# A change to a kernel

A Trainium2 kernel in raw Bass. Each change is traced through the code before it is run; then its result is given, and at the end why.

## The inputs

From the reference program:

~~~python
D_MODEL = 2048
BATCH = 1
SEQ = 256
DEPTH = 1
DEC_BATCH = 8
DEC_SEQ = 8
PAST_LEN = 2048
PAGE_SIZE = 128
E_A = D_MODEL // 2
HA = 4
DA = E_A // HA
CHUNK = 128
HB = 4
E_B = D_MODEL // 2
DV = E_B // HB
DK = DV // 2
K_B = HB * DK
GATE_RANK = 16
GATE_TAU = 16.0
GLA_CHUNK = 16
PLE_DIM = 256
EPS = 1e-6
SPLIT_SIZES = (E_A, E_A, E_A, K_B, K_B, E_B, E_B, GATE_RANK, D_MODEL, D_MODEL)
N_IN = sum(SPLIT_SIZES)
kernel_name = "hybrid_gmlp_gla_gated_merge_step"
_drawn_inputs = setup_inputs
def setup_inputs(seed: int = 0) -> dict:
    key = jax.random.key(seed)
    ks = jax.random.split(key, 20)
    f32 = jnp.float32
    nrm = lambda k, shape, scale: jax.random.normal(k, shape, f32) * scale
    return {
        "x_prompt": nrm(ks[0], (BATCH, SEQ, D_MODEL), 1.0),
        "x_sample": nrm(ks[1], (DEC_BATCH, DEC_SEQ, D_MODEL), 1.0),
        "p_prompt": nrm(ks[2], (DEPTH, BATCH, SEQ, PLE_DIM), 1.0),
        "p_sample": nrm(ks[3], (DEPTH, DEC_BATCH, DEC_SEQ, PLE_DIM), 1.0),
        "state_gla": nrm(ks[4], (DEPTH, DEC_BATCH, HB, DK, DV), 0.5),
        "g_pre": 1.0 + nrm(ks[5], (DEPTH, D_MODEL), 0.05),
        "w_in": nrm(ks[6], (DEPTH, D_MODEL, N_IN), D_MODEL ** -0.5),
        "g_v": 1.0 + nrm(ks[7], (DEPTH, E_A), 0.05),
        "w_s": nrm(ks[8], (DEPTH, HA, CHUNK, CHUNK), CHUNK ** -0.5),
        "b_s": 1.0 + nrm(ks[9], (DEPTH, HA, CHUNK), 0.1),
        "w_a2": nrm(ks[10], (DEPTH, GATE_RANK, K_B), GATE_RANK ** -0.5),
        "b_a": nrm(ks[11], (DEPTH, K_B), 0.1),
        "g_o": 1.0 + nrm(ks[12], (DEPTH, HB, DV), 0.05),
        "w_pa": nrm(ks[13], (DEPTH, E_A, D_MODEL), E_A ** -0.5),
        "w_pb": nrm(ks[14], (DEPTH, E_B, D_MODEL), E_B ** -0.5),
        "w_o": nrm(ks[15], (DEPTH, D_MODEL, D_MODEL), D_MODEL ** -0.5),
        "g_post": 1.0 + nrm(ks[16], (DEPTH, D_MODEL), 0.05),
        "w_pg": nrm(ks[17], (DEPTH, D_MODEL, D_MODEL), D_MODEL ** -0.5),
        "w_pe": nrm(ks[18], (DEPTH, PLE_DIM, D_MODEL), PLE_DIM ** -0.5),
    }
def setup_inputs(seed=0):
    import zlib
    import numpy as np
    out = dict(_drawn_inputs(seed))
    spreads = {}
    factors = {}
    for name, (base, spread) in spreads.items():
        noise = np.random.default_rng([zlib.crc32(name.encode()), seed]).standard_normal(out[name].shape)
        drawn = base * np.exp(spread * noise) if base else spread * noise
        out[name] = __import__('jax').numpy.asarray(drawn.astype(out[name].dtype))
    for name, factor in factors.items():
        out[name] = (out[name] * factor).astype(out[name].dtype)
    return out
~~~

## The kernel

This version passes the check below. Parts that the changes do not touch are left out, as marked.

~~~python
from contextlib import ExitStack, contextmanager
import concourse.bass as bass
import numpy as np
from concourse import mybir
F32, F32R, I32 = mybir.dt.float32, mybir.dt.float32r, mybir.dt.int32
ACT = mybir.ActivationFunctionType
ALU = mybir.AluOpType
P = 128
D = 2048
SEQ, CHUNK = 256, 128
DEC_B, DEC_L = 8, 8
DEC = DEC_B * DEC_L
T = SEQ + DEC
EA = EB = D // 2
HA, HB = 4, 4
WAVE = 4
DV, DK = EB // HB, EB // HB // 2
RANK, TAU, EPS = 16, 16.0, 1e-6
PLE = 256
KX = D // P
KE = EA // P
# ... lines 22 to 27 left out
S_Q = S_K + HB
S_V = S_Q + HB
S_ZB = S_V + KE
S_VA = S_ZB + KE
# ... lines 32 to 39 left out
C_GPRE, C_GV, C_GO, C_BA, C_GPOST, C_PARAMS = 0, KX, KX + KE, KX + 2 * KE, KX + 2 * KE + HB, 2 * KX + 2 * KE + HB
# ... lines 41 to 56 left out
def repeat(eng, n, per):
    starts = {t: t.value for t in per}
    with eng.Fori(0, n) as i:
        for t, by in per.items():
            t.base, t.k = starts[t] + by * i, 0
        yield i
        for t, by in per.items():
            assert t.k == by, (t.sem, t.k, by)
    for t, by in per.items():
        t.base, t.k = starts[t] + by * n, 0
def build(nc, A, O):
    ctx = ExitStack()
    with ctx:
# ... lines 70 to 73 left out
        KB = 1024
# ... lines 75 to 78 left out
        def at(name, off, shape, dtype=F32):
            assert off + int(np.prod(shape[1:])) * 4 <= total, name
            return nc.alloc_sbuf_tensor_at(name, shape, dtype, offset=start + off)
        W0, XG0, M0, Y0, X0, C0 = 0, 48 * KB, 88 * KB, 128 * KB, 168 * KB, 188 * KB
# ... lines 83 to 86 left out
        xhi = at("x_hi", XG0, [P, KX, T], F32R)
        xlo = at("x_lo", XG0 + 20 * KB, [P, KX, T], F32R)
# ... lines 89 to 119 left out
        q_x = at("q_among_zeros", M0 + 7 * slot, [P, HB, DEC_B, BLK])
        oq = at("o_old_states", M0 + 5 * slot + 2 * TB, [P, DEC_B // GRP, DV])
        za_gate = at("za_gate", M0, [P, KE, T])
        va_t = at("va_tokens", Y0 + 28 * KB, [P, 2, EA])
        wb = at("w_s_dec_rows", Y0 + 21 * KB, [P, DEC_L + 1, KE, DEC_L])
        sp_part = at("spatial_dec_part", Y0 + 15 * KB, [P, KE, DEC])
        ws_0 = at("w_s_t_0", M0 + 7 * slot, [P, HA, CHUNK])
        cv = at("v_new", M0 + 7 * slot + 2 * KB, [P, KE, DEC])
        v_sq = at("v_sq", M0 + 5 * slot, [P, T])
        v_sum = at("v_sum", M0 + 5 * slot + TB, [P, T])
        r_o = at("r_o", M0 + 6 * slot, [P, HB, SEQ])
        r_heads = at("r_heads", M0 + 39 * KB, [P, SEQ])
        mhi = at("m_hi", M0, [P, KX, T], F32R)
        mlo = at("m_lo", M0 + 20 * KB, [P, KX, T], F32R)
        vx_t = at("v_stacked_rows", Y0, [P, DEC_B, DV], F32R)
        kx_t = at("k_stacked_rows", Y0 + 8 * KB, [P, DEC_B, DK], F32R)
        v_ts = at("v_tokens_dec", Y0 + 12 * KB, [DEC, EB])
        att_s = at("att_dec", Y0 + 16 * KB, [DEC, HB, DEC])
        st = at("state", Y0 + 17 * KB, [P, KE, DK])
        v_t = at("v_tokens", Y0 + 20 * KB, [P, 2, EB])
        v_hi = at("v_tokens_hi", M0 + 12 * KB, [P, KE, 2, P], F32R)
        v_lo = at("v_tokens_lo", Y0 + 20 * KB, [P, 2, EB], F32R)
        ak = at("att_and_kd", Y0 + 28 * KB, [P, 2, HB, SEQ + DK])
        ak_hi_0 = at("att_and_kd_hi_0", M0, [P, HB, SEQ + DK], F32R)
        ak_hi_1 = [at(f"att_and_kd_hi_1{n}", o, [P, HB // 2, P + DK], F32R) for n, o in enumerate((Y0 + 18 * KB, M0 + 28 * KB))]
        AK_PARTS = ((0, 0, HB, ak_hi_0), (1, 0, HB // 2, ak_hi_1[0]), (1, HB // 2, HB, ak_hi_1[1]))
        ak_lo = at("att_and_kd_lo", Y0 + 28 * KB, [P, 2, HB, SEQ + DK], F32R)
        wr_raw = at("w_alr_raw", Y0 + 23 * KB, [P, KX, BLK])
        wr = at("w_alr_scaled", Y0 + 25 * KB, [P, KX, BLK])
        places = [at(f"state_dec{n}", o, [P, HB, DV]) for n, o in
                  enumerate((M0 + 4 * slot, M0, M0 + 4 * KB, Y0 + 17 * KB, Y0 + 24 * KB, M0 + 6 * slot))]
        s0 = [places[n] for n in (0, 1, 2, 4, 3, 5, 0, 4)]
        o_sq = at("o_sq", M0 + 8 * KB, [P, 2, SEQ])
        o_sum = at("o_sum", Y0 + 36 * KB, [P, HB, SEQ])
        yhi = [at(n, Y0 + o * KB, [P, KE, T], F32R) for n, o in (("ya_hi", 0), ("yb_hi", 20))]
# ... lines 155 to 160 stand in the diff
        zb_gate = at("zb_gate", X0 + 10 * KB, [P, KE, T])
        mo_sb = at("mo", X0, [P, KX, T])
        off = C0
        small = {}
        for name, shape in (("params", [P, C_PARAMS]), ("consts", [P, C_CONSTS]), ("w_s_t", [P, HA, CHUNK]),
                            ("b_s_sb", [P, HA, CHUNK]), ("decays", [P, HB, 2 * NBLK + 8]),
                            ("r_tok", [P, T]), ("tmp", [P, 4, T]), ("sig", [P, 2, T]), ("warm", [P, 8])):
            if name == "tmp":
                last_parts = at("last_squares_parts", off + 2 * TB, [P, 2, T], F32R)
            small[name] = at(name, off, shape)
            off += -(-int(np.prod(shape[1:])) * 4 // 32) * 32
        ones_r = at("ones_r", off, [P, P], F32R)
        par, con, wst, bs = (small[n] for n in ("params", "consts", "w_s_t", "b_s_sb"))
        decays, r_tok, tmp, sig = (small[n] for n in ("decays", "r_tok", "tmp", "sig"))
        ident, ones = con[:, C_ID:C_ID + P], con[:, C_ONE:C_ONE + P]
        def col(c, i):
            return par[:, c + i:c + i + 1]
        def new_tokens(x):
            return x[:, :, SEQ:T].rearrange("p h (b t) -> p b h t", t=DEC_L)
        bank = [ctx.enter_context(nc.psum_tensor(f"bank{b}", [P, 512], F32)) for b in range(8)]
        VT_STEPS = {S_V + 5: (0, 4), S_V + 7: (4, 2), S_ZB: (6, 2), S_ZB + 2: (8, 8), S_ZB + 5: (16, 8), S_ZB + 6: (24, 8)}
        KT_STEPS = {S_ZB + 3: (0, 8), S_ZB + 4: (8, 8)}
        OP_BANKS = (0, 2, 3, 4, 5, 6, 7, 1)
        PE_BANKS = ((4, 5, 6, 7), (0, 1, 2, 3), (4, 5, 6, 7), (0, 1, 2, 3))
        VAT_STEPS = (0, 0, 0, 0, 4, 4, 4, 4, 0, 3, 5, 5, 3)
        R_VA, R_OS = 2 * DEC, 2 * DEC + 2
        OT_STEPS = {5: (0, 6), 6: (6, 4), 7: (10, 6)}
        D64, D128, DDEC = NBLK, NBLK + 4, NBLK + 5
        PG_BANKS = (4, 5, 6, 7)
        SP_BANKS = (2, 3, 5, 6, 7, 4, 2, 3)
# ... lines 191 to 193 left out
        x_first, w_first = sem("x_first_loaded"), sem("w_first_loaded")
        x_third, w_third = sem("x_third_loaded"), sem("w_third_loaded")
        hi_half, lo_half = sem("w_half_hi"), sem("w_half_lo")
        par_loaded, consts_loaded, alrw_loaded = sem("par_loaded"), sem("consts_loaded"), sem("alrw_loaded")
# ... lines 198 to 231 left out
        oq_done, oq_copied = sem("o_old_states_done"), sem("o_old_states_copied")
        kv_done, st_ready = sem("kv_done"), sem("st_ready")
        o_turned, os_squared = sem("o_turned"), sem("o_samples_squared")
        vs_split, o_summed = sem("va_squares_split"), sem("o_summed")
        ws_masked = sem("ws_masked")
        va_normed, vat_ready = sem("va_normed"), sem("vat_ready")
        ws_scaled = sem("ws_scaled")
        wb_loaded, sp_dec_ready = sem("w_s_dec_rows_loaded"), sem("sp_dec_ready")
        samples_gated = sem("samples_gated")
        sp_done, sp_read = sem("sp_done"), sem("sp_read")
        s0_loaded = [sem(f"s0_loaded{b}") for b in range(DEC_B)]
        s0_stored = [sem(f"s0_stored{b}") for b in range(DEC_B)]
        st_stored, cv_stored = sem("st_stored"), sem("cv_stored")
        sig_done = sem("sig_done")
        gate_ready = sem("gate_ready")
        branch_gated = sem("branch_gated")
        yb_full = sem("yb_full")
        y_full, y_rounded, y_split = sem("y_full"), sem("y_rounded"), sem("y_split")
        m_full, m_rounded, m_split = sem("m_full"), sem("m_rounded"), sem("m_split")
        p_loaded, p_rounded, p_split = sem("p_loaded"), sem("p_rounded"), sem("p_split")
        xr_loaded = [sem(f"xr_loaded{c}") for c in range(4)]
        pe_read, last_kept, last_done = sem("pe_read"), sem("last_kept"), sem("last_done")
        sum_last, hn_ready, h_full, h_rounded, h_split = sem("sum_last"), sem("hn_ready"), sem("h_full"), sem("h_rounded"), sem("h_split")
        out_ready, out_stored = sem("out_ready"), sem("out_stored")
        dve_own, act_own, pool_own = sem("dve_own"), sem("act_own"), sem("pool_own")
        r_rows = nc.dram_tensor("r_rows", (HB, SEQ), F32, kind="Internal").ap()
        v_rows = nc.dram_tensor("v_rows", (DEC_B, 2, 2, DEC_L, EB), F32, kind="Internal").ap()
        k_rows = nc.dram_tensor("k_rows", (DEC_B, 2, 2, DEC_L, HB * DK), F32, kind="Internal").ap()
        block = ctx.enter_context(nc.Block())
        @block.sync
        def _(sp):
            def load_x(c):
                sp.dma_start(x_sb[:, XB * c:XB * c + XB, :], A["x_t"][:, XB * c:XB * c + XB, :])\
# ... lines 265 to 271 stand in the diff
                half = slice(WAVE * (k % 2), WAVE * (k % 2) + WAVE)
                sp.dma_start(x_sb[:, k:k + 1, :], A["x_t"][:, k:k + 1, :]).then_inc(x_third if k == 2 else x_loaded[1], 16)
                sp.dma_start(raw[:, 1, half], A["w_units"][1][:, half]).then_inc(w_third if k == 2 else raw_loaded[1], 16)
            for c in range(2, 4):
                load_x(c)
                load_unit(c)
            for c in range(4, XC):
                load_x(c)
            sp.dma_start(wr_raw[:], A["w_alr"]).then_inc(alrw_loaded, 16)
            for u in range(4, 8):
                sp.wait_ge(lo_ready, u - 3)
                load_unit(u)
                if u == 5:
                    for dst, name in ((con, "consts"), (wa2, "w_a2_rows"), (wst, "w_s_t"), (bs, "b_s_rows")):
                        sp.dma_start(dst[:], A[name]).then_inc(consts_loaded, 16)
            def store_part(part, twin):
                sp.dma_start(v_rows[:, twin, part], v_parts[:, part, :].bitcast(F32)).then_inc(rows_stored, 16)
                sp.dma_start(k_rows[:, part, twin], k_parts[:, part, :].bitcast(F32)).then_inc(rows_stored, 16)
            def load_rows(h):
                rows = slice(BLK * h, BLK * h + BLK)
                sp.dma_start(vx_t[rows, :, :].bitcast(F32), v_rows[:, :, :, :, DV * h:DV * h + DV]
                             .rearrange("b m n t v -> (m n t) b v")).then_inc(rows_loaded, 16)
                sp.dma_start(kx_t[rows, :, :].bitcast(F32), k_rows[:, :, :, :, DK * h:DK * h + DK]
                             .rearrange("b m n t v -> (m n t) b v")).then_inc(rows_loaded, 16)
            turn = (S_ZB + 6) // 2
            with sp.Fori(2, turn) as i:
                for q in range(4):
                    sp.wait_ge(lo_ready, 4 * i + (q - 3))
                    sp.dma_start(raw[:, q], A["w_units"][4 * i + q]).then_inc(raw_loaded[q], 16)
            for u in range(4 * turn, 4 * turn + 12):
                sp.wait_ge(lo_ready, u - 3)
                load_unit(u)
                n = u - 4 * turn - 2
                if n in (0, 1):
                    sp.wait_ge(parts_hi, 2)
                    store_part(0, n)
                if n in (2, 3):
                    sp.wait_ge(parts_lo, 2)
                    store_part(1, n - 2)
                if 4 <= n < 4 + HB:
                    sp.wait_ge(rows_stored, 16 * 8)
                    load_rows(n - 4)
            with sp.Fori(turn + 3, UNITS // 4) as i:
                for q in range(4):
                    sp.wait_ge(lo_ready, 4 * i + (q - 3))
                    sp.dma_start(raw[:, q], A["w_units"][4 * i + q]).then_inc(raw_loaded[q], 16)
        @block.scalar
        def _(act):
# ... lines 320 to 332 left out
            act.dma_start(raw[:, 0, 0:WAVE], A["w_units"][0][:, 0:WAVE]).then_inc(w_first, 16)
            act.dma_start(raw[:, 0, WAVE:UK], A["w_units"][0][:, WAVE:UK]).then_inc(raw_loaded[0], 16)
            act.wait_ge(att_zeroed, 1)
            act.activation(small["warm"][0:1, 1:2], ak[0:1, 1, 0, P:P + 1], ACT.Copy).then_inc(tables_loaded, 1)
            for c in range(XC):
                for k in (2 * c, 2 * c + 1):
                    if k == 1:
                        act.wait_ge(par_loaded, 16)
                        act.wait_ge(x_first, 16)
# ... lines 342 to 345 left out
                    if k:
                        act.activation(xhi[:, k, :], x_sb[:, k, :], ACT.Copy, scale=col(C_GPRE, k)).then_inc(x_rounded, 1)
# ... lines 348 to 358 left out
                act.activation(squares[:, 2 * c:2 * c + 2, :], x_sb[:, 2 * c:2 * c + 2, :], ACT.Square).then_inc(squared, 1)
# ... lines 360 to 362 left out
            for s in range(S_K + 2, S_V):
# ... lines 364 to 374 left out
            for t, s in enumerate(range(S_V, S_ZB)):
# ... lines 376 to 387 left out
            def load_s0(b):
                act.dma_start(s0[b][:], A["s0"][b].rearrange("h d v -> d h v")).then_inc(s0_loaded[b], 16)
            def finish(b):
                act.wait_ge(st_ready, HB * (b + 1))
# ... lines 392 to 397 left out
            def round_att_and_kd(lo, hi):
                for c, h0, h1, x in AK_PARTS:
                    act.activation(x[:, :, max(lo - P * c, 0):hi - P * c], ak[:, c, h0:h1, max(lo, P * c):hi], ACT.Copy)\
                       .then_inc(ak_rounded, 1)
            for t, s in enumerate(range(S_ZB, S_VA)):
# ... lines 403 to 407 left out
                if t == 0:
                    act.wait_ge(att_done, 1)
                    act.wait_ge(att_masked, 3)
                    for sub in range(2):
                        r0, r1 = 2 * BLK * sub, 2 * BLK * sub + BLK
                        part = bank[6][:, 0:P].rearrange("p (h t) -> p h t", h=HB)
                        for c in range(2):
                            act.activation(ak[r0:r1, c, :, P * c + r1:P * c + r1 + BLK], part[r0 + BLK * c:r1 + BLK * c],
                                           ACT.Copy).then_inc(att_copied, 1)
                    part = bank[7][:, 0:2 * P].rearrange("p (h t) -> p h t", h=HB)
                    for c in range(2):
                        act.activation(ak[0:64, c, :, P * c + 64:P * c + P], part[64 * c:64 * c + 64], ACT.Copy)\
                           .then_inc(att_copied, 1)
                    act.activation(ak[:, 0, :, P:SEQ], bank[2][:, :].rearrange("p (h t) -> p h t", h=HB), ACT.Copy)\
# ... lines 422 to 439 left out
            for c, s in enumerate(range(S_VA, S_ZA)):
# ... lines 441 to 449 left out
                if c == 2:
                    act.wait_ge(st_stored, 16)
                    load_s0(4)
                    act.dma_start(wb[:], A["w_s_dec_rows"]).then_inc(wb_loaded, 16)
# ... lines 454 to 469 left out
            for b, s in enumerate(range(S_ZA, S_U)):
                if b == 0:
                    act.wait_ge(oq_done, DEC_B)
# ... lines 473 to 478 left out
                if b == 1:
# ... lines 480 to 486 left out
                    for g in range(2):
                        act.activation(oq[:, g, :], bank[2 + g][:, 0:DV], ACT.Copy, scale=tmp[:, 3, R_OS + g:R_OS + g + 1])\
                           .then_inc(oq_copied, 1)
# ... lines 490 to 504 left out
            for b in range(DEC_B):
                act.wait_ge(s0_stored[b], 16)
            act.wait_ge(cv_stored, 16)
            for j, s in enumerate(range(S_U, S_GATE)):
# ... lines 509 to 512 left out
                act.activation(yhi[1][:, j, :], o_sb[:, j, :], ACT.Copy, scale=col(C_GO, j)).then_inc(y_rounded, 1)
            with repeat(act, KX // 2, {sig_t: 4, m_full_t: 2}) as i:
# ... lines 515 to 531 left out
            act.dma_start(p_raw[:], A["p_t"]).then_inc(p_loaded, 16)
            for c in range(4):
                act.dma_start(h_sb[:, 4 * c:4 * c + 4, :], A["x_t"][:, 4 * c:4 * c + 4, :]).then_inc(xr_loaded[c], 16)
# ... lines 535 to 538 left out
            with repeat(act, KX // 2 - 2, {}) as i:
# ... lines 540 to 589 left out
            with repeat(act, KX // 2 - 3, {sig_t: 2, out_t: 2}) as i:
                for b in range(2):
                    split_hi(S_PG + WAVE + b, i)
                    last_gate(S_PG + WAVE + b, b, i)
                    store(2 * i + (WAVE - 2 + b))
            for j in range(KX - 2, KX):
                last_gate(S_PG + j, j % 2)
                store(j - 2)
            store(KX - 2)
            store(KX - 1)
            act.wait_ge(out_stored, 16 * KX)
        @block.vector
        def _(dve):
            own = Tally(dve_own)
            acc_t = Tally(acc_read)
            sig_t = Tally(sig_done, 2 * KE)
            m_full_t, m_round_t = Tally(m_full), Tally(m_rounded)
            out_t = Tally(out_ready)
            st_t = Tally(st_ready)
            def then(ins):
                own.up(ins)
                dve.wait_ge(dve_own, own.value)
            def low(q, ready, used):
                dve.wait_ge(hi_ready, ready)
                dve.wait_ge(units_used, used)
                dve.tensor_tensor(wlo[:, q], raw[:, q], whi[:, q].bitcast(F32), ALU.subtract).then_inc(lo_ready, 1)
            def split_lo(s, i=None, halves=(0, 1)):
                for half in halves:
                    u = 2 * (s + 2) + half
                    low(2 * (s % 2) + half, *((u + 1, u - 3) if i is None else (4 * i + (u + 1), 4 * i + (u - 3))))
            def sums(s, i=None, by=4):
                dve.wait_ge(units_used, 2 * s + 2 if i is None else by * i + (2 * s + 2))
# ... lines 622 to 628 stand in the diff
            for c in range(XC):
# ... lines 630 to 638 stand in the diff
                                             ALU.mult, ALU.subtract).then_inc(x_split, 1)
                    if k in (0, 2):
                        dve.wait_ge(hi_half, c + 1)
                        dve.tensor_tensor(wlo[:, c, 0:WAVE], raw[:, c, 0:WAVE], whi[:, c, 0:WAVE].bitcast(F32),
                                          ALU.subtract).then_inc(lo_half, 1)
                    if k in (1, 3):
                        dve.wait_ge(hi_ready, c + 1)
                        dve.tensor_tensor(wlo[:, c, WAVE:UK], raw[:, c, WAVE:UK], whi[:, c, WAVE:UK].bitcast(F32),
                                          ALU.subtract).then_inc(lo_ready, 1)
                if c > 1:
                    dve.wait_ge(hi_ready, c + 1)
                    if c >= 4:
                        dve.wait_ge(units_used, c - 3)
                    dve.tensor_tensor(wlo[:, c % 4], raw[:, c % 4], whi[:, c % 4].bitcast(F32), ALU.subtract)\
                       .then_inc(lo_ready, 1)
                if c == XC - 1:
                    dve.wait_ge(alrw_loaded, 16)
                    dve.wait_ge(par_loaded, 16)
                    dve.tensor_tensor(wr[:], wr_raw[:], par[:, C_GPRE:C_GPRE + KX].unsqueeze(2).to_broadcast([P, KX, BLK]),
                                      ALU.mult).then_inc(alrw_ready, 1)
                if c >= 2:
                    add_squares(c - 1)
            add_squares(XC - 1)
            def add_in_parts(parts, total, x, y):
                own.up(dve.tensor_tensor(parts[:, 0, :], x, y, ALU.add))
                then(dve.tensor_tensor(total, x, y, ALU.add))
                return dve.tensor_tensor(parts[:, 1, :], total, parts[:, 0, :].bitcast(F32), ALU.subtract)
            add_in_parts(sq_parts, squares[:, 4, :], squares[:, 0, :], squares[:, 1, :]).then_inc(sq_ready, 1)
            dve.wait_ge(consts_loaded, 16 * 4)
            dve.tensor_copy(ones_r[:], ones).then_inc(ones_set, 1)
            r = r_tok[:, :]
            def spans():
# ... lines 671 to 674 left out
                end_d = dec[0][:, :, :, DEC_L - 1:DEC_L].to_broadcast([P, HB, DEC_B, DEC_L])
# ... lines 676 to 679 left out
            for s in range(S_K + 2, S_V):
# ... lines 681 to 701 left out
                if s == S_Q + 2:
                    dve.wait_ge(logits_done, 1)
                    for h in range(HB):
                        own.up(dve.tensor_scalar(k_dec[:, h, :], bank[2 + h][:, 0:T], col(C_BA, h), None, ALU.add))
# ... lines 706 to 717 left out
            def keep_decays():
# ... lines 719 to 723 left out
                then(dve.tensor_copy(decays[:, :, DDEC:DDEC + DEC_B], ends_d))
            blk_k = k_dec[:, :, 0:SEQ].rearrange("p h (c t) -> p h c t", t=BLK)
            blk_q = q_dec[:, :, 0:SEQ].rearrange("p h (c t) -> p h c t", t=BLK)
            def decayed(out, x, d0, d1=None, step=1, positions=BLK):
                if d0 is None:
                    return dve.tensor_copy(out, x)
                n = 1 if d1 is None else len(range(d0, d1, step))
                by = decays[:, :, d0:(d0 + 1 if d1 is None else d1):step]
# ... lines 732 to 780 left out
            def some_v_to_tokens(s):
                if s in VT_STEPS:
                    first, n = VT_STEPS[s]
                    dve.wait_ge(acc_read, S_V + 4 if first + n <= 16 else S_V + KE)
                    for m in range(first, first + n):
                        v_to_tokens(m)
            for t, s in enumerate(range(S_V, S_ZB)):
# ... lines 788 to 804 left out
            def k_to_tokens(n):
                ct, pf = n // 4, n % 4
                rows, to = slice(BLK * ct, BLK * ct + BLK), slice(BLK * pf, BLK * pf + BLK)
                dve.transpose(ak[rows, :, :, SEQ:SEQ + DK].rearrange("p c h f -> p h c f")[:, :, :, to],
                              k_256[to, :, :].rearrange("p h (c q t) -> p h c q t", c=2, t=BLK)[:, :, :, ct, :])\
                   .then_inc(kdt_ready, 1)
            for t, s in enumerate(range(S_ZB, S_VA)):
                split_lo(s)
                gate_input(s, t)
                if t == 0:
                    dve.wait_ge(att_zeroed, 3)
                    dve.wait_ge(att_done, 1)
                    for c in range(2):
                        for g in range(4):
                            b0, b1 = BLK * g, BLK * g + BLK
                            mask = con[b0:b1, C_ATT + b0:C_ATT + b1].bitcast(I32).unsqueeze(1).to_broadcast([BLK, HB, BLK])
                            last = dve.copy_predicated(ak[b0:b1, c, :, P * c + b0:P * c + b1], mask,
# ... lines 822 to 829 left out
                if t == 1:
                    dve.wait_ge(acc_read, S_V + KE)
# ... lines 832 to 853 left out
            def some_to_tokens(step):
                if VAT_STEPS[step]:
                    dve.wait_ge(acc_read, S_VA + (4 if step < KE else KE))
                for n in range(sum(VAT_STEPS[:step]), sum(VAT_STEPS[:step + 1])):
# ... lines 858 to 868 left out
            def spatial_dec(positions):
                for n in positions:
                    x = cv_s[:, :, :, n:n + 1].to_broadcast([P, KE, DEC_B, DEC_L - n])
                    w = wb[:, n, :, n:].unsqueeze(2).to_broadcast([P, KE, DEC_B, DEC_L - n])
# ... lines 873 to 894 left out
            for b, s in enumerate(range(S_ZA, S_U)):
                if b == 0:
                    dve.wait_ge(o_summed, 1)
                    variance(r_heads[:, :], r_heads[:, :], DV)
                    new_state(DEC_B - 2)
# ... lines 900 to 902 left out
                if b == 0:
                    new_state(DEC_B - 1)
# ... lines 905 to 912 left out
                if b in OT_STEPS:
                    first, n = OT_STEPS[b]
                    dve.wait_ge(oq_copied, 2)
# ... lines 916 to 923 left out
                if b >= 4:
                    dve.wait_ge(sp_done, b // 2 - 1)
                    for c in range(2):
                        i = 2 * (b - 4) + c
                        h = i // 2
                        dve.scalar_tensor_tensor(sp_sb[:, i, 0:SEQ].rearrange("p (c t) -> p c t", t=CHUNK),
                                                 bank[SP_BANKS[i]][:, 0:SEQ].rearrange("p (c t) -> p c t", t=CHUNK), col(C_GV, i),
# ... lines 931 to 938 left out
                if b == 6:
                    spatial_dec(range(5, DEC_L))
                    dve.tensor_tensor(sum_s, sum_s, wb[:, DEC_L].unsqueeze(2).to_broadcast([P, KE, DEC_B, DEC_L]), ALU.add)\
                       .then_inc(sp_dec_ready, 1)
            def y_low(j):
# ... lines 944 to 947 left out
                dve.scalar_tensor_tensor(ylo[1][:, j, :], o_sb[:, j, :], col(C_GO, j), yhi[1][:, j, :].bitcast(F32),
# ... lines 949 to 967 left out
            with repeat(dve, KX // 2, {acc_t: 6, sig_t: 4, own: 2, m_full_t: 2, m_round_t: 2}) as i:
# ... lines 969 to 1002 left out
            with repeat(dve, KX // 2 - 2, {acc_t: 2}) as i:
# ... lines 1004 to 1013 left out
            def h_norm(k):
                dve.scalar_tensor_tensor(mo_sb[:, k, :], mo_sb[:, k, :], col(C_GPOST, k), r, ALU.mult, ALU.mult)\
# ... lines 1016 to 1053 left out
            with repeat(dve, KX // 2 - 3, {sig_t: 2, acc_t: 2, out_t: 2}) as i:
# ... lines 1055 to 1061 left out
        def _(pool):
# ... lines 1063 to 1066 left out
            for x in (ak[:, 1, :, P:SEQ], ak[:, 0, :, 0:P], att_s[:]):
# ... lines 1068 to 1090 left out
            def split_att_and_kd(n, lo, hi):
                for m, (c, h0, h1, x) in enumerate(AK_PARTS):
                    pool.wait_ge(ak_rounded, n + m + 1)
                    a, b = max(lo, P * c), hi
                    pool.tensor_tensor(ak_lo[:, c, h0:h1, a:b], ak[:, c, h0:h1, a:b],
# ... lines 1096 to 1147 left out
            with repeat(pool, KX - 3, {own: 2}) as i:
# ... lines 1149 to 1153 left out
            pool.tensor_tensor(sig[:, 0, :], sig[:, 0, :], sig[:, 1, :], ALU.add).then_inc(sq_ready, 1)
        @block.tensor
        def _(pe):
            def product(acc, q, hi, lo, k0, first, last, used=True, wait_k=None):
                for k in range(UK):
                    if wait_k is not None:
                        pe.wait_ge(wait_k, k0 + k + 1)
                    h, l = whi[:, q, k, :], wlo[:, q, k, :]
                    pe.matmul(acc, h, hi[:, k0 + k, :], start=first and k == 0, stop=False)
                    pe.matmul(acc, h, lo[:, k0 + k, :], start=False, stop=False)
                    m = pe.matmul(acc, l, hi[:, k0 + k, :], start=False, stop=last and k == UK - 1)
                m.then_inc(units_used, 1)
            def ready(u, i=None, by=4):
                pe.wait_ge(lo_ready, u + 1 if i is None else by * i + (u + 1))
            def step(s, hi, lo, i=None, by=2, free=None, wait_k=None, acc=None):
                if free is not False:
                    n = s - 1 if free is None else free
                    pe.wait_ge(acc_read, n if i is None else by * i + n)
                acc = acc or bank[s % 2]
                for half in range(2):
                    ready(2 * s + half, i, 2 * by)
                    product(acc[:, 0:T], 2 * (s % 2) + half, hi, lo, UK * half, half == 0, half == 1,
                            wait_k=wait_k)
            def sum_parts(acc, parts):
                pe.matmul(acc, ones_r[:], parts[:, 0, :], start=True, stop=False)
                return pe.matmul(acc, ones_r[:], parts[:, 1, :], start=False, stop=True)
            def sum_partitions(acc, x):
                return pe.matmul(acc, ones, x, start=True, stop=True)
            def three(acc, h, l, hi, lo, first, last):
                pe.matmul(acc, h, hi, start=first, stop=False)
# ... lines 1184 to 1191 stand in the diff
                for k0 in range(0, KX, groups):
                    for g in range(groups):
                        m = pe.matmul(bank[4][BLK * g:BLK * (g + 1), 0:T], wr[:, k0 + g, :], x_sb[:, k0 + g, :],
                                      start=k0 == 0, stop=k0 == KX - groups)
                return m
            for c in range(XC):
                for k in (2 * c, 2 * c + 1):
                    blocks = range(WAVE * (k % 2), WAVE * (k % 2) + WAVE)
                    if k == 0:
                        pe.wait_ge(x_first_rounded, 1)
                    else:
                        pe.wait_ge(x_rounded, k)
                    if k in (0, 2):
                        pe.wait_ge(hi_half, c + 1)
                    else:
                        pe.wait_ge(hi_ready, c + 1)
                    for n, w in enumerate(blocks):
                        pe.matmul(bank[n][:, 0:T], whi[:, c % 4, w, :], xhi[:, k, :], start=k == 0, stop=False)
                    pe.wait_ge(x_split, k + 1)
                    for n, w in enumerate(blocks):
                        pe.matmul(bank[n][:, 0:T], whi[:, c % 4, w, :], xlo[:, k, :], start=False, stop=False)
                    if k in (0, 2):
                        pe.wait_ge(lo_half, c + 1)
                    else:
                        pe.wait_ge(lo_ready, c + 1)
                    for n, w in enumerate(blocks):
                        m = pe.matmul(bank[n][:, 0:T], wlo[:, c % 4, w, :], xhi[:, k, :], start=False, stop=k == KX - 1)
                m.then_inc(units_used, 1)
            pe.wait_ge(alrw_ready, 1)
            rank_parts().then_inc(alr_done, 1)
            pe.wait_ge(consts_loaded, 16 * 4)
            pe.wait_ge(sq_ready, 1)
            pe.wait_ge(ones_set, 1)
            sum_parts(bank[5][:, 0:T], sq_parts).then_inc(sum_done, 1)
            for s in range(S_Q, S_V):
                n = s - S_Q
                if n < 2:
                    step(s, xhi, xlo, acc=bank[Q_BANKS[n]], free=False)
                else:
                    step(s, xhi, xlo, acc=bank[Q_BANKS[n]], free=S_Q)
                if n == 1:
                    pe.wait_ge(alr_ready, 1)
                    pe.wait_ge(wa_split, 1)
                    pe.wait_ge(acc_read, S_Q)
                    for h in range(HB):
                        for w in (wa_hi, wa_lo):
# ... lines 1238 to 1246 stand in the diff
                    acc = bank[OP_BANKS[i]][:, P * c:SEQ + DK]
                    x_hi = ak_hi_1[h // 2][:, h % 2, :] if c else ak_hi_0[:, h, :]
                    x_lo = ak_lo[:, c, h, P * c:SEQ + DK]
                    pe.matmul(acc, v_hi[:, i, c, :], x_hi, start=c == 0, stop=False, skip_group_check=True)
                    pe.matmul(acc, v_hi[:, i, c, :], x_lo, start=False, stop=False, skip_group_check=True)
                    m = pe.matmul(acc, v_lo[:, c, dv], x_hi, start=False, stop=c == 1, skip_group_check=True)
                m.then_inc(op_done, 1)
            for t, s in enumerate(range(S_ZB, S_VA)):
                step(s, xhi, xlo)
                if t == 0:
                    pe.wait_ge(gla_in, 6)
                    for h in range(HB):
                        pe.matmul(bank[2][:, P * h:P * h + P], k_128[:, h, :], q_128[:, h, :], start=True, stop=True)
                    for h in range(HB):
                        for c in range(2):
                            pe.matmul(bank[7][64 * c:64 * c + 64, 64 * h:64 * h + 64], k_64[:, h, c, :], q_64[:, h, c, :],
                                      start=True, stop=True)
                    for h in range(HB):
                        r0 = DEC * (h % 2)
                        pe.matmul(bank[3][r0:r0 + DEC, DEC * (h // 2):DEC * (h // 2) + DEC], k_mid[:, h, SEQ:T],
                                  q_mid[:, h, SEQ:T], start=True, stop=True)
                    for h in range(HB):
                        for g in range(4):
                            t0 = P * (g % 2) + 2 * BLK * (g // 2)
                            pe.matmul(bank[6][BLK * g:BLK * g + BLK, BLK * h:BLK * h + BLK], k_dec[:, h, t0:t0 + BLK],
                                      q_dec[:, h, t0 + BLK:t0 + 2 * BLK], start=True, stop=True)
                    for c in range(2):
                        for h in range(HB):
                            for g in range(4):
# ... lines 1276 to 1288 left out
            def sequences(b0):
# ... lines 1290 to 1293 left out
                                      start=True, stop=True)
                    m.then_inc(kv_done, 1)
                if b0 == 0:
                    for g in range(2):
                        for h in range(HB):
                            pe.matmul(bank[2 + g][BLK * h:BLK * h + BLK, 0:DV],
                                      att_s[BLK * g:BLK * g + BLK, h, BLK * g:BLK * g + BLK],
                                      v_ts[BLK * g:BLK * g + BLK, DV * h:DV * h + DV], start=True, stop=False,
                                      skip_group_check=True)
                for b in (b0, b0 + 1):
                    pe.wait_ge(s0_loaded[b], 16)
                    for h in range(HB):
                        m = pe.matmul(bank[2 + b // GRP][BLK * h:BLK * h + BLK, 0:DV], q_x[:, h, b, :],
                                      s0[b][:, h, :], start=False, stop=b % GRP == GRP - 1, skip_group_check=True)
                    m.then_inc(oq_done, 1)
                if b0 == DEC_B - 2:
                    pe.wait_ge(o_squared, HB)
                    for h in range(HB):
                        m = pe.matmul(bank[3][BLK * h:BLK * h + BLK, SEQ:2 * SEQ], ones[:, 0:BLK], o_sum[:, h, :], start=True, stop=True)
                    m.then_inc(sum_done, 1)
            for c, s in enumerate(range(S_VA, S_ZA)):
                if c < 2:
                    pe.wait_ge(op_copied, 2 * KE if c else 2)
                step(s, xhi, xlo)
                if c == 1:
                    pe.wait_ge(rows_loaded, 16 * 2 * HB)
                    pe.wait_ge(vts_ready, 2 * (P // BLK))
                    pe.wait_ge(q_ready, GRP)
                if c % 2:
                    if c > 1:
# ... lines 1324 to 1329 stand in the diff
                    pe.wait_ge(st_ready, HB * DEC_B)
# ... lines 1331 to 1338 stand in the diff
                        pe.wait_ge(sp_read, 2)
                    for i in range(2 * (b - 4), 2 * (b - 4) + 4):
                        for t in range(2):
                            m = pe.matmul(bank[SP_BANKS[i]][:, P * t:P * t + P], va_t[:, t, P * i:P * i + P],
                                          (wst if t else ws_0)[:, i // 2, :], start=True, stop=True)
                    m.then_inc(sp_done, 1)
            for j, s in enumerate(range(S_U, S_GATE)):
                step(s, xhi, xlo)
            with repeat(pe, KX // 2, {}) as i:
                for b in range(2):
                    for g in range(2):
                        step(S_GATE + 3 * b + g, xhi, xlo, i, 6)
                    s = S_GATE + 3 * b + 2
                    pe.wait_ge(y_split, 2 * KE)
                    pe.wait_ge(acc_read, 6 * i + (s - 1))
                    for half in range(2):
                        ready(2 * s + half, i, 12)
                        product(bank[2 + half][:, 0:T], 2 * (s % 2) + half, yhi[half], ylo[half], 0, True, True)
            step(S_WO, mhi, mlo, wait_k=m_split)
            step(S_WO + 1, mhi, mlo)
            with repeat(pe, KX // 2 - 1, {}) as i:
                for b in range(2):
                    step(S_WO + 2 + b, mhi, mlo, i)
            pe.wait_ge(p_split, 1)
            for n in range(4):
                if n == 1:
                    pe.wait_ge(acc_read, S_PE)
                ready(2 * S_PE + n)
                for c in range(4 if n < 3 else 3):
                    if n == 0 and c == 3:
# ... lines 1369 to 1397 left out
            for b in range(2):
                step(S_PG + WAVE + b, mhi, mlo, free=False)
            with repeat(pe, KX // 2 - 3, {}) as i:
                for b in range(2):
                    step(S_PG + WAVE + 2 + b, mhi, mlo, i, free=S_PE + WAVE + 1 + b)
# ... lines 1403 to 1407 left out
def columns():
    sizes = (EA, EA, EA, HB * DK, HB * DK, EB, EB, RANK, D, D)
    u, va, za, q, k, vb, zb, lr, ma, mb = np.cumsum((0,) + sizes[:-1]).tolist()
    order = [s + P * i for s, n in ((k, HB), (q, HB), (vb, KE), (zb, KE), (va, KE), (za, KE), (u, KE)) for i in range(n)]
    return order, lr, ma, mb
def constants():
    c = np.zeros((P, C_CONSTS), np.float32)
    c[:, C_ID:C_ID + P] = np.eye(P)
    c[:, C_ONE:C_ONE + P] = 1
    s, t = np.mgrid[0:P, 0:P]
    c[:, C_ATT:C_ATT + P] = (s // BLK == t // BLK) & (t >= s)
    s, t = np.mgrid[0:DEC, 0:DEC]
    c[:, C_ATS:C_ATS + DEC] = np.tile((s // DEC_L == t // DEC_L) & (t >= s), (P // DEC, 1))
# ... lines 1421 to 1423 left out
    c[:, C_LOWER] = np.where(np.arange(P) % BLK < RANK, 0, -1)
    return c
def kernel(**inputs):
    import concourse.bacc as _bacc
    from concourse.bass_utils import run_bass_kernel_spmd as _run
    a = {n: np.asarray(v) for n, v in inputs.items()}
    f32 = np.float32
    def tokens_last(prompt, sample):
        x = np.concatenate([prompt.reshape(SEQ, -1), sample.reshape(DEC, -1)])
        return np.ascontiguousarray(x.reshape(T, -1, P).transpose(2, 1, 0))
    order, lr, ma, mb = columns()
    w_in, w_pa, w_pb, w_o, w_pg, w_pe = (a[n][0] for n in ("w_in", "w_pa", "w_pb", "w_o", "w_pg", "w_pe"))
    units = np.empty((UNITS, P, UK, P), f32)
    at = [0]
    def add(w, c):
        for k in range(0, w.shape[0], UK * P):
            units[at[0]] = w[k:k + UK * P, c:c + P].reshape(UK, P, P).transpose(1, 0, 2)
            at[0] += 1
    def add_wave(w, cols):
        for u in range(KX // 2):
            rows = w[2 * u * P:2 * (u + 1) * P].reshape(2, P, -1)
            for k in range(2):
                for n, c in enumerate(cols):
                    units[at[0], :, WAVE * k + n] = rows[k][:, c:c + P]
            at[0] += 1
    add_wave(w_in, order[:WAVE])
    for c in order[WAVE:]:
        add(w_in, c)
    for j in range(KX):
        add(w_in, ma + P * j)
        add(w_in, mb + P * j)
        add(w_pa, P * j)
        add(w_pb, P * j)
    for j in range(KX):
        add(w_o, P * j)
    for j in range(0, KX, 4):
        units[at[0]] = w_pe[:, P * j:P * (j + 4)].reshape(2, P, 4, P).transpose(1, 2, 0, 3).reshape(P, UK, P)
        at[0] += 1
    add_wave(w_pg, [P * j for j in range(WAVE)])
    for j in range(WAVE, KX):
# ... lines 1464 to 1474 stand in the diff
        "params": np.ascontiguousarray(params),
        "consts": constants(),
        "w_s_t": np.ascontiguousarray(w_s.transpose(2, 0, 1)),
        "w_s_dec_rows": np.ascontiguousarray(w_s_dec.reshape(P, DEC_L + 1, KE, DEC_L)),
        "b_s_rows": np.ascontiguousarray(np.broadcast_to(a["b_s"][0][None], (P, HA, CHUNK))),
        "w_a2_rows": np.concatenate([a["w_a2"][0]] * (P // RANK)),
        "s0": np.ascontiguousarray(a["state_gla"][0]),
    }
    outs = {"y": (P, KX, T), "st_prompt": (KE, P, DK), "st_dec": (DEC_B, HB, DK, DV), "cv": (KE, P, DEC)}
    nc = _bacc.Bacc("TRN2", target_bir_lowering=False, num_devices=1)
    A = {n: nc.dram_tensor(f"in_{n}", v.shape, F32, kind="ExternalInput").ap() for n, v in arrays.items()}
    O = {n: nc.dram_tensor(f"out_{n}", s, F32, kind="ExternalOutput").ap() for n, s in outs.items()}
    build(nc, A, O)
    got = _run(nc, [{f"in_{n}": v for n, v in arrays.items()}], core_ids=[0]).results[0]
    y = got["out_y"].transpose(2, 1, 0).reshape(T, D)
    return (
        y[:SEQ].reshape(1, SEQ, D),
        y[SEQ:].reshape(DEC_B, DEC_L, D),
        got["out_st_prompt"].reshape(HB, DV, DK).transpose(0, 2, 1)[None, None],
        got["out_st_dec"][None],
        got["out_cv"].transpose(2, 0, 1).reshape(1, DEC_B, DEC_L, EA),
    )
~~~

## The check

Each version is built for the chip and then run in the instruction-level simulator with its race detector on. The run must end, and the outputs must be finite and agree with the reference within bounds. A version can fail by a data race, a semaphore race, a deadlock, NaN or inf, wrong values, a read of memory that it has not written, or a refusal by the build. The simulator fills memory that was never written with NaN and refuses most reads of bytes that still belong to an earlier tile.

## Change 1, to the kernel above

~~~diff
--- before.py
+++ after.py
@@ -155,6 +155,7 @@
         ylo = [at(n, Y0 + o * KB, [P, KE, T], F32R) for n, o in (("ya_lo", 10), ("yb_lo", 30))]
         h_sb = at("h", Y0, [P, KX, T])
         x_sb = at("x_sb", X0, [P, KX, T])
+        x_0 = at("x_first_and_scale", X0 - 4, [P, 1 + T])
         v_sb = at("v_b", X0, [P, KE, T])
         va_sb = at("v_a", X0, [P, KE, T])
         sp_sb = at("spatial", X0, [P, KE, T])
@@ -265,7 +266,7 @@
                   .then_inc(x_loaded[c], 16)
             def load_unit(u):
                 sp.dma_start(raw[:, u % 4], A["w_units"][u]).then_inc(raw_loaded[u % 4], 16)
-            sp.dma_start(x_sb[:, 0:1, :], A["x_t"][:, 0:1, :]).then_inc(x_first, 16)
+            sp.dma_start(x_0[:], A["x_first"]).then_inc(x_first, 16)
             sp.dma_start(par[:, :], A["params"]).then_inc(par_loaded, 16)
             sp.dma_start(x_sb[:, 1:2, :], A["x_t"][:, 1:2, :]).then_inc(x_loaded[0], 16)
             for k in (2, 3):
@@ -622,7 +623,6 @@
             def variance(out, src, n):
                 then(dve.tensor_scalar(out, src, 1.0 / n, EPS, ALU.mult, ALU.add))
                 dve.reciprocal(out, out).then_inc(var_ready, 1)
-            dve.wait_ge(par_loaded, 16)
             def add_squares(c):
                 dve.wait_ge(squared, c + 1)
                 then(dve.tensor_tensor(squares[:, 0:2, :], squares[:, 0:2, :], squares[:, 2 * c:2 * c + 2, :], ALU.add))
@@ -630,9 +630,10 @@
                 for k in (2 * c, 2 * c + 1):
                     if k == 0:
                         dve.wait_ge(x_first, 16)
-                        dve.tensor_scalar(xhi[:, 0, :], x_sb[:, 0, :], col(C_GPRE, 0), None, ALU.mult)\
+                        dve.tensor_scalar(xhi[:, 0, :], x_0[:, 1:1 + T], x_0[:, 0:1], None, ALU.mult)\
                            .then_inc(x_first_rounded, 1)
                         dve.wait_ge(x_first_rounded, 1)
+                        dve.wait_ge(par_loaded, 16)
                     else:
                         dve.wait_ge(x_rounded, k)
                     dve.scalar_tensor_tensor(xlo[:, k, :], x_sb[:, k, :], col(C_GPRE, k), xhi[:, k, :].bitcast(F32),
@@ -1184,8 +1185,8 @@
                 pe.matmul(acc, h, lo, start=False, stop=False)
                 return pe.matmul(acc, l, hi, start=False, stop=last)
             pe.wait_ge(att_zeroed, 1)
-            for n in range(5):
-                pe.matmul(bank[7][:, 0:2 * P].rearrange("p (h t) -> p h t", h=2), ak[:, 1, 0, P:SEQ], ak[:, 1, 0:2, P:SEQ],
+            for n in (2, 2, 2, 2, 1):
+                pe.matmul(bank[7][:, 0:n * P].rearrange("p (h t) -> p h t", h=n), ak[:, 1, 0, P:SEQ], ak[:, 1, 0:n, P:SEQ],
                           start=True, stop=True)
             def rank_parts():
                 groups = P // BLK
@@ -1238,9 +1239,8 @@
                             m = pe.matmul(bank[2 + h][:, 0:T], w[:, DK * h:DK * h + DK], alr_hl[:, :], start=w is wa_hi,
                                           stop=w is wa_lo)
                     m.then_inc(logits_done, 1)
-            with repeat(pe, KE // 2, {}) as i:
-                for b in range(2):
-                    step(S_V + b, xhi, xlo, i)
+            for s in range(S_V, S_ZB):
+                step(s, xhi, xlo)
             def o_and_state(i):
                 h, dv = i // 2, slice(P * i, P * i + P)
                 for c in range(2):
@@ -1324,6 +1324,9 @@
                         pe.wait_ge(st_ready, HB * (c - 1))
                     sequences(c - 1)
             for b, s in enumerate(range(S_ZA, S_U)):
+                if b == 4:
+                    pe.wait_ge(st_ready, HB * DEC_B)
+                    pe.wait_ge(oq_copied, 2)
                 step(s, xhi, xlo)
                 if b == 1:
                     pe.wait_ge(vs_split, 1)
@@ -1331,8 +1334,6 @@
                     sum_parts(bank[4][:, 0:T], last_parts).then_inc(sum_done, 1)
                 if b in (4, 6):
                     if b == 4:
-                        pe.wait_ge(st_ready, HB * DEC_B)
-                        pe.wait_ge(oq_copied, 2)
                         pe.wait_ge(vat_ready, sum(VAT_STEPS))
                         pe.wait_ge(ws_scaled, 2)
                     else:
@@ -1464,11 +1465,13 @@
         add(w_pg, P * j)
     assert at[0] == UNITS
     params = np.concatenate([a[n][0].reshape(-1, P).T for n in ("g_pre", "g_v", "g_o", "b_a", "g_post")], axis=1)
+    x_t = tokens_last(a["x_prompt"], a["x_sample"])
     w_s = a["w_s"][0]
     w_s_dec = np.concatenate([w_s[:, :DEC_L, :DEC_L].transpose(2, 0, 1), a["b_s"][0][None, :, :DEC_L]])
     w_s_dec = np.broadcast_to(w_s_dec[None, :, :, None], (P, DEC_L + 1, HA, KE // HA, DEC_L))
     arrays = {
-        "x_t": tokens_last(a["x_prompt"], a["x_sample"]),
+        "x_t": x_t,
+        "x_first": np.concatenate([params[:, C_GPRE:C_GPRE + 1], x_t[:, 0, :]], axis=1),
         "p_t": tokens_last(a["p_prompt"][0], a["p_sample"][0]),
         "w_units": units,
         "w_alr": np.concatenate([w_in[:, lr:lr + RANK].reshape(KX, P, RANK).transpose(1, 0, 2)] * (BLK // RANK), axis=2),
~~~

### Trace

1. The diff, hunk by hunk.
 - SBUF: new tile `x_0`, `[P, 1 + T]` fp32, at `X0 - 4`.
 - SP queue: the first load writes `x_0` from the new DRAM input `x_first` instead of `x_sb[:, 0:1, :]`; semaphore `x_first` still rises by 16.
 - DVE: `dve.wait_ge(par_loaded, 16)` is dropped ahead of the loop and put back after the first rounding. The first rounding reads `x_0`.
 - PE opening: five matmuls into bank 7 now have widths 2, 2, 2, 2, 1 blocks.
 - PE V units: the `repeat` loop becomes `for s in range(S_V, S_ZB)`.
 - PE ZA units: the waits on `st_ready` and `oq_copied` move from after to before `step` at b = 4.
 - Host: `x_t` is named and `x_first` is built.

2. Bytes of `x_0`. T = 256 + 64 = 320, so the tile holds 321 words, 1284 bytes, from X0 - 4 to X0 + 1280. Word 0 is at X0 - 4 and words 1 to 320 begin at X0. `x_sb` begins at X0 with row length T, so `x_0[:, 1:1 + T]` is exactly `x_sb[:, 0, :]`. The assert in `at` has X0 - 4 + 1284, far under `total`. Every operand starts on a multiple of 4; the Trainium skill's SBUF page asks for element-size alignment only, and fp32 meets it.

3. Who else owns X0 - 4? X0 = 168 KB = Y0 + 40 KB. `ak` starts at Y0 + 28 KB and has 2 * 4 * 384 * 4 = 12288 bytes, so it ends at Y0 + 40 KB exactly. The word is `ak[:, 1, 3, 383]`, the last column of the key part. Does something early write it? The opening zeroing names `ak[:, 1, :, P:SEQ]`, `ak[:, 0, :, 0:P]` and `att_s`. The furthest of those in `ak` is element 7 * 384 + 255 = 2943; the word is element 3071. Even the bounding range stops short. `tables_loaded` reads element (1, 0, 128) and the PE opening reads heads 0 and 1, columns 128 to 255; neither touches it.

4. Later writers of the same word: `k_to_tokens` writes `ak[rows, :, :, SEQ:SEQ + DK]` on DVE during or after the V units. `x_0[:, 0:1]` is read by DVE once, and `dve.wait_ge(x_first_rounded, 1)` waits for that read's instruction to finish. The DMA write was complete before it through `dve.wait_ge(x_first, 16)`. So the order is DMA, read, later write. `o_sum`, `yb_lo` and others that end at Y0 + 40 KB belong to later phases. Part of the layout (`squares` and other tiles of the left-out lines) is not printed; no printed tile conflicts at the start.

5. Is the load the right data? `params` has `g_pre` reshaped to `[KX, P]` and transposed in columns 0 to 15, and `C_GPRE` is 0, so `params[:, 0:1]` is the scale for k = 0, shape (128, 1). `x_t` is `[P, KX, T]`, so `x_t[:, 0, :]` is (128, 320). The concatenation on axis 1 is (128, 321), equal to the tile. `params` is defined above `x_t`, and `x_t` above `arrays`. Memory order: `x_t[:, 0, :]` is row-major, so the joined array comes out row-major by numpy's tie rule. `x_first` is fp32 like the rest, and `A["x_first"]` exists because `A` is made from `arrays`.

6. DVE first rounding. `dve.tensor_scalar(xhi[:, 0, :], x_0[:, 1:1 + T], x_0[:, 0:1], None, ALU.mult)`: input and output are both [128, 320], the scalar is [128, 1] fp32, all in SBUF from partition 0. The product equals the old one. Does the lost `par_loaded` wait expose a `col` read? The next instruction, `scalar_tensor_tensor` with `col(C_GPRE, k)`, comes after the new `dve.wait_ge(par_loaded, 16)`. All other DVE uses of `par` are later on that queue. The one parameter load raises it to 16, and the wait for `x_first_rounded` does not depend on it: no cycle. `add_squares` and `variance` are only definitions at the place where the wait stood.

7. Other readers of `x_sb[:, 0, :]`. ACT waits for `x_first` at k = 1 before the square of blocks 0 and 1. The `xlo` instruction on DVE follows the wait on `x_first`. PE's `rank_parts` reads it after `x_split` waits. Each stays ordered behind the one DMA that wrote those bytes. The remaining `x_loaded[0]` load writes block 1 only, starting at X0 + 1280, where `x_0` ends. No overlap.

8. PE opening. For n = 1 the output is `bank[7][:, 0:128]` viewed as [128, 1, 128] and the moving operand is `ak[:, 1, 0:1, 128:256]`, the same shape. Moving operands for n = 2 are as before, 256 columns, inside one bank. All read zeroed bytes after `att_zeroed`. Could the shorter last one leave bank 7 different? The first four still write columns 0 to 255, and the attention use of bank 7 in S_ZB begins with `start=True`.

9. V units. KE = 8, so eight steps. Old trip i, b: `acc_read` wait 2i + S_V + b - 1; new: s - 1 with s = S_V + 2i + b. First: S_V - 1 both. Middle, i = 2, b = 0: S_V + 3 both. Last, i = 3, b = 1: S_V + 6 both. `lo_ready`: old 4i + 2(S_V + b) + half + 1, new 2s + half + 1, equal. Bank s % 2 and weight slot 2 * (s % 2) + half are unchanged since 2i is even. Eight steps raise `units_used` by 16, as four trips of two did. `repeat` had an empty dict, so no tally is lost.

10. Moved waits at b = 4: `st_ready` >= 32 and `oq_copied` >= 2 now precede step S_ZA + 4. Can either need that step? `new_state(DEC_B - 1)`, the last batch's four increments, is in DVE's b = 0 trip; its `kv_done` comes from `sequences(DEC_B - 2)` in the earlier PE loop. `oq_copied` is raised in ACT's b = 1 trip, after `oq_done` reaches 8 in that same earlier loop.

11. Possible cycle through the weight splits: DVE's `split_lo(s)` makes units 2(s + 2) and 2(s + 2) + 1 and waits `units_used` u - 3, that is 2s + 1 and 2s + 2, the end of step s. Applied two steps ahead, step b = 4 takes lo units of DVE trip 2, so trip 0 is already past. Those units need `hi_ready`, whose ACT instructions are in left-out lines. The ACT trip-1 helper sum at PE b = 1 (`last_parts`, `sum_done`) is before b = 4, and `sp_done`, the product of b = 4, is first waited for by DVE at b >= 4. Nothing printed makes trip 0 or 1 depend on step 4. No deadlock is found.

12. Does the move weaken the spatial matmuls? Their banks 2, 3, 5, 6, 7, 4 are still written after both waits, since the waits come earlier on the same queue. `vat_ready` and `ws_scaled` remain next to them, and the `sp_read` branch keeps b = 6. The step itself uses bank 0 or 1.

13. Weighing. Three hunks are equal reorderings, and the last matmul is only narrower. The riskiest access is the scalar word at X0 - 4, inside `ak`. It closes by `dve.wait_ge(x_first, 16)` before the read, `dve.wait_ge(x_first_rounded, 1)` after it, and the zeroing ranges that miss column 383 of head 3. What remains open is the unprinted part of the layout and any stricter alignment in the allocator. The forecast is a pass.

Verdict before the run: it passes the check (chance of passing: 85 in 100).

### Result

The version was refused by the build.

~~~text
AssertionError: SBUF tensor x_first_and_scale_127 offset=188540 not aligned to 32
  line 1490, in kernel: build(nc, A, O)
  line 158, in build: x_0 = at("x_first_and_scale", X0 - 4, [P, 1 + T])
  line 81, in at: return nc.alloc_sbuf_tensor_at(name, shape, dtype, offset=start + off)
~~~

## Trying a fix

The message says that the build refused `x_first_and_scale_127` because its offset, 188540, is not aligned to 32. Line 158 asks for `X0 - 4`, and `at` passes `start + off` to `alloc_sbuf_tensor_at`. So `start + X0` is 188544, which is 32 * 5892, and 188540 leaves remainder 28. The new declaration set it off. Step 2 tested only an operand's element alignment; the allocator asks 32 bytes of a tile's base. A repair needs an aligned base with the scale still just below the row at `X0`. A base of `X0 - 32` with `8 + T` columns puts column 7 at `X0 - 4` and column 8 at `X0`. The load and both reads must take those columns; loading only from column 7 leaves the bytes below `X0 - 4` untouched.

~~~diff
--- before.py
+++ after.py
@@ -156,5 +156,5 @@
         h_sb = at("h", Y0, [P, KX, T])
         x_sb = at("x_sb", X0, [P, KX, T])
-        x_0 = at("x_first_and_scale", X0 - 4, [P, 1 + T])
+        x_0 = at("x_first_and_scale", X0 - 32, [P, 8 + T])
         v_sb = at("v_b", X0, [P, KE, T])
         va_sb = at("v_a", X0, [P, KE, T])
@@ -267,5 +267,5 @@
             def load_unit(u):
                 sp.dma_start(raw[:, u % 4], A["w_units"][u]).then_inc(raw_loaded[u % 4], 16)
-            sp.dma_start(x_0[:], A["x_first"]).then_inc(x_first, 16)
+            sp.dma_start(x_0[:, 7:8 + T], A["x_first"]).then_inc(x_first, 16)
             sp.dma_start(par[:, :], A["params"]).then_inc(par_loaded, 16)
             sp.dma_start(x_sb[:, 1:2, :], A["x_t"][:, 1:2, :]).then_inc(x_loaded[0], 16)
@@ -631,5 +631,5 @@
                     if k == 0:
                         dve.wait_ge(x_first, 16)
-                        dve.tensor_scalar(xhi[:, 0, :], x_0[:, 1:1 + T], x_0[:, 0:1], None, ALU.mult)\
+                        dve.tensor_scalar(xhi[:, 0, :], x_0[:, 8:8 + T], x_0[:, 7:8], None, ALU.mult)\
                            .then_inc(x_first_rounded, 1)
                         dve.wait_ge(x_first_rounded, 1)
~~~

The base becomes 188512, which is 32 * 5891, so the refusal should go. The load still moves 321 words to the bytes the change chose, and the first row stays on `x_sb[:, 0, :]`. Seven padding columns are neither written nor read. The remaining risk is a left-out tile that uses the word at `X0 - 4` early, or a fault in the moved waits that the refusal hid. Both look unlikely, so a pass is expected. Chance of passing: 88 in 100.

The patched version read memory that it had not written, or went out of bounds.

~~~text
RuntimeError: Attempt to read data for sbuf tensor x_sb_126 (id: 84) accessed memory that's potentially conflicting with
  - x_first_and_scale_127 (line 81, 
~~~

### A second try, on top of the first

The alignment refusal is gone, and a fault that it hid now shows. The message, cut after `line 81,`, refuses a read through `x_sb_126` of bytes that belong to `x_first_and_scale_127`. The change loads row 0 through `x_0`, but `scalar_tensor_tensor`, ACT's `Square` and `rank_parts` still read it as `x_sb`. Step 7 ordered these readers behind the DMA but did not ask which tile owned the bytes. Patching readers singly would split the `Square` over blocks 0 and 1 and could miss left-out reads. A repair has to give the load and every reader one tile: allocate the scale and all `KX` rows as `x_0`, and make `x_sb` a view of its columns from 8. That keeps the single load and every address.

~~~diff
--- before.py
+++ after.py
@@ -155,6 +155,6 @@
         ylo = [at(n, Y0 + o * KB, [P, KE, T], F32R) for n, o in (("ya_lo", 10), ("yb_lo", 30))]
         h_sb = at("h", Y0, [P, KX, T])
-        x_sb = at("x_sb", X0, [P, KX, T])
-        x_0 = at("x_first_and_scale", X0 - 32, [P, 8 + T])
+        x_0 = at("x_first_and_scale", X0 - 32, [P, 8 + KX * T])
+        x_sb = x_0[:, 8:8 + KX * T].rearrange("p (k t) -> p k t", t=T)
         v_sb = at("v_b", X0, [P, KE, T])
         va_sb = at("v_a", X0, [P, KE, T])
~~~

Column 8 lies at `X0`, so the view keeps the old addresses, and the tile ends at `X0 + 20 * KB`, which is `C0`, as before. Loads and reads of all rows now share one tile. New risks are a left-out use of `x_sb` that a view does not support and an early left-out owner of the word at `X0 - 4`. Printed uses only slice it, and the kernel already slices other rearranged views, so a pass is expected. Chance of passing: 88 in 100.

The patched version passed the check.

The two runs bear out both faults: the alignment refusal went with the first patch, the ownership refusal with the second. The first patch cures the alignment fault by moving the tile's base. The second keeps the same loads and reads at the same addresses and only names the bytes through one tile, so it quiets the simulator's ownership check and mends nothing that a chip would meet. Neither adds a wait; the patched version was not run on a chip. It keeps every hunk, though the moved waits and unrolled V units were never tested alone. The seven unused columns below the scale lie over the end of `ak`, as the scale does, and take no space from it. Loading row 0 through `x_sb` and the scale through its own aligned tile, with a second load, is another place to mend.

## Why change 1 failed

The builder requires an SBUF tensor's offset to be a multiple of 32; this rule comes from the message. It concerns a tensor's offset, not a slice's start, so the scale may sit at X0 - 4 as a slice of an aligned tile. Before the change no tile was placed there, and `x_sb` began on an aligned address.

The second fault has its own rule: the simulator assigns bytes to the tile that last wrote them and refuses most reads through another tile, even at the same addresses and behind the right semaphore. Before the change row 0 was both loaded and read as `x_sb`.

On a chip. The build refuses this version, so no program exists and nothing reaches a chip.

The trace in hindsight. Step 2 stopped short: "Every operand starts on a multiple of 4; the Trainium skill's SBUF page asks for element-size alignment only, and fp32 meets it." That page's rule is about an instruction operand's start address. The sentence is true of operands, but it does not settle where the builder may place a tensor, which is another question. Step 13 named "any stricter alignment in the allocator" as open and still forecast a pass.

The printed code held a strong hint: the small tensors are placed with `off += -(-int(np.prod(shape[1:])) * 4 // 32) * 32`, which rounds every size up to a multiple of 32 bytes.

Step 7 missed the second fault. "Each stays ordered behind the one DMA that wrote those bytes" is true of the order, but the check's own description says that it refuses most reads of bytes that still belong to an earlier tile. Equal addresses, which step 2 had shown, do not make two tiles one.

The shapes in step 5 and the counts in steps 3, 9 and 10 stand on recount.

To carry over. When a change places a tensor at a hand-computed SBUF offset, divide that offset by 32 as the builder does, and do not let the element-size rule for operands stand in for it. Rounding to 32 in the kernel's own layout code is a sign of the allocator's rule. When a load moves to a new tile over old bytes, list every reader of those bytes and make each read through the tile that was written, or through a view of it.
